# A change to a kernel

A Trainium2 kernel in Tile for eight cores. Each change is traced through the code before it is run; then its result is given, and at the end why.

## The inputs

From the reference program:

~~~python
D_MODEL = 1024
BATCH = 1
SEQ = 1024
DEPTH = 2
GRID_W = 64
N_MIXERS = 2
NA_HEADS = 16
NA_HEAD_DIM = D_MODEL // NA_HEADS
NA_KH = 8
NA_KW = 16
DA_HEADS = 8
DA_HEAD_DIM = D_MODEL // (2 * DA_HEADS)
Q_BLOCK = 128
T5_BUCKETS = 32
T5_MAX_DIST = 128
D_FF = 2816
CONV_WIDTH = 3
PLE_DIM = 256
N_NORMS = 5
N_A_LAYERS = (DEPTH + 1) // 2
N_B_LAYERS = DEPTH // 2
EPS = 1e-6
kernel_name = "hybrid_natten_diffattn_convglu_encoder"
_drawn_inputs = setup_float32
def setup_float32(seed: int = 0) -> dict:
    key = jax.random.key(0)
    ks = jax.random.split(key, 20)
    f32 = jnp.float32
    D, F = D_MODEL, D_FF
    nrm = lambda k, s: jax.random.normal(k, s, f32)
    return {
        'x': nrm(ks[0], (BATCH, SEQ, D)),
        'p': nrm(ks[1], (DEPTH, BATCH, SEQ, PLE_DIM)),
        'norm_g': 1.0 + 0.05 * nrm(ks[2], (DEPTH, N_NORMS, D)),
        'na_w_qkv': nrm(ks[3], (N_A_LAYERS, D, 3 * D)) * D ** -0.5,
        'na_rpb': 0.1 * nrm(ks[4], (N_A_LAYERS, NA_HEADS, 2 * NA_KH - 1, 2 * NA_KW - 1)),
        'na_w_o': nrm(ks[5], (N_A_LAYERS, D, D)) * D ** -0.5,
        'da_w_qkv': nrm(ks[6], (N_B_LAYERS, D, 3 * D)) * D ** -0.5,
        'da_lambda': 0.1 * nrm(ks[7], (N_B_LAYERS, 4, DA_HEAD_DIM)),
        'da_subln_g': 1.0 + 0.05 * nrm(ks[8], (N_B_LAYERS, 2 * DA_HEAD_DIM)),
        'da_w_o': nrm(ks[9], (N_B_LAYERS, D, D)) * D ** -0.5,
        't5_table': 0.1 * nrm(ks[10], (T5_BUCKETS, DA_HEADS)),
        'ffn_w_in': nrm(ks[11], (DEPTH, D, 2 * F)) * D ** -0.5,
        'ffn_conv_w': nrm(ks[12], (DEPTH, CONV_WIDTH, F)) * CONV_WIDTH ** -0.5,
        'ffn_conv_b': 0.02 * nrm(ks[13], (DEPTH, F)),
        'ffn_w_out': nrm(ks[14], (DEPTH, F, D)) * F ** -0.5,
        'ple_w_gate': nrm(ks[15], (DEPTH, D, D)) * D ** -0.5,
        'ple_w_proj': nrm(ks[16], (DEPTH, PLE_DIM, D)) * PLE_DIM ** -0.5,
    }
def setup_float32(seed=0):
    import zlib
    import numpy as np
    out = dict(_drawn_inputs(seed))
    spreads = {}
    factors = {'t5_table': 3.679, 'ffn_conv_b': 3.834}
    for name, (base, spread) in spreads.items():
        noise = np.random.default_rng([zlib.crc32(name.encode()), seed]).standard_normal(out[name].shape)
        drawn = base * np.exp(spread * noise) if base else spread * noise
        out[name] = __import__('jax').numpy.asarray(drawn.astype(out[name].dtype))
    for name, factor in factors.items():
        out[name] = (out[name] * factor).astype(out[name].dtype)
    return out
def setup_inputs():
    return {k: jnp.asarray(v).astype(jnp.bfloat16) for k, v in setup_float32(0).items()}
~~~

## The kernel

This version passes the check below. Parts that the changes do not touch are left out, as marked.

~~~python
from contextlib import ExitStack
import numpy as np
from concourse import bass, mybir
from concourse.libnrt import PhysicalAddress, get_dma_mask_from_physical, logical_to_physical_core_id
BF = mybir.dt.bfloat16
F32 = mybir.dt.float32
A = mybir.AluOpType
AF = mybir.ActivationFunctionType
GROUP = [list(range(8))]
D = 1024
NCH = 11
EPS = 1e-6
# ... lines 13 to 43 left out
def kernel(tc, ins, outs):
# ... lines 45 to 56 left out
    with ExitStack() as es:
# ... lines 58 to 61 left out
        wk = es.enter_context(tc.sbuf_pool(name="work", bufs=2))
        st = es.enter_context(tc.sbuf_pool(name="stat", bufs=3))
        xall = b16.tile([128, 8, 1024], BF, name="xall", tag="b16")
        wqkv0 = cp.tile([128, 8, 3, 128], BF, name="wqkv0")
        wqkv1 = cp.tile([128, 8, 3, 128], BF, name="wqkv1")
        ident = cp.tile([128, 128], BF, name="ident")
        flip = cp.tile([128, 128], BF, name="flip")
        mask = cp.tile([128, 64], BF, name="mask")
        prm = [cp.tile([128, 128], BF, name=f"prm{l}") for l in range(2)]
        neghalf = cp.tile([128, 8], F32, name="neghalf")
        def load_prm(l, eng):
            eng.dma_start(out=prm[l][88:128, :], in_=ins["norm_g"][l].rearrange("n (k p) -> (n k) p", p=128))
            eng.dma_start(out=prm[l][0:33, :], in_=ins["ffn_conv_w"][l].rearrange("t (j p) -> (t j) p", p=128))
            eng.dma_start(out=prm[l][33:44, :], in_=ins["ffn_conv_b"][l].rearrange("(j p) -> j p", p=128))
# ... lines 76 to 82 left out
        nc.gpsimd.memset(neghalf[:], -0.5)
        for t in range(4):
            nc.sync.dma_start(out=xall[:, t, :], in_=x_d[0, t * 128:(t + 1) * 128, :])
        nc.scalar.dma_start(out=ident[:], in_=identity_d[:, :])
# ... lines 87 to 94 left out
        tg = [wk.tile([128, 468], BF, name=f"tg{h}", tag="wT") for h in range(2)]
# ... lines 96 to 103 left out
        nc.sync.dma_start(out=flip[:], in_=flip_d[:, :])
        def make_table(h):
            a = tg[h][:, 0:64]
            win = bass.AP(tensor=a.tensor, offset=a.offset, ap=[list(a.ap[0]), [31, 14], [1, 64]])
            nc.gpsimd.tensor_tensor(out=te[:, h], in0=win,
                                    in1=mask[:].unsqueeze(1).to_broadcast([128, 14, 64]), op=A.add)
# ... lines 110 to 115 left out
        def load_gb(l):
            for i, n in enumerate((1, 3)):
# ... lines 118 to 120 left out
        def load_big(src, after=None):
# ... lines 122 to 128 left out
        def load_win(l, cols, after=None):
            t = wp.tile([128, 8, 256], BF, name="wff", tag="wff")
            hold(t, after)
            at = 0
            for c0, n in cols:
                nc.sync.dma_start(out=t[:, :, at:at + n],
                                  in_=ins["ffn_w_in"][l, :, bass.ds(par * 1408 + c0, n)]
                                  .rearrange("(k p) c -> p k c", p=128))
                at += n
            return t
        def load_wout(l, g, after=None):
# ... lines 140 to 146 left out
        def load_tail1(l, wo_src):
            w = {"val": {}, "gate": {}}
            w["wo"] = load_big(wo_src)
# ... lines 150 to 154 left out
        def load_in(l, w, lo, hi, after=None):
            for kind, g in (ORDER + (("x", 5),))[lo:hi]:
# ... lines 157 to 173 left out
        for j in range(3):
            load_qkv(wqkv1, ins["da_w_qkv"], j)
# ... lines 176 to 186 left out
        S32 = 1.0 / 32.0
        def sq_act(src, acc, scale=S32):
            n = src.shape[-1]
            jk = wk.tile([128, 1024], BF, name="jkA", tag="jkA", bufs=1)
            nc.scalar.activation(jk[:, 0:n], src, AF.Square, scale=scale, accum_out=acc)
        def sq_dve(src, acc, scale, init):
            n = src.shape[-1]
            jk = ap_.tile([128, 1024], BF, name="jkD", tag="pp")
            nc.vector.tensor_tensor_reduce(out=jk[:, 0:n], in0=src, in1=src, scale=scale, scalar=init,
                                           op0=A.mult, op1=A.add, accum_out=acc)
        def pow_sum(a, b):
            w = a.shape[-1]
            s = st.tile([128, w], F32, name="psum_", tag=f"psum{w}")
            nc.gpsimd.tensor_tensor(out=s[:], in0=a, in1=b, op=A.add)
            r = st.tile([128, w], F32, name="prs", tag=f"prs{w}")
            nc.gpsimd.tensor_tensor(out=r[:], in0=s[:], in1=neghalf[:, 0:w], op=A.pow)
            return r
        def pow_eps(a, eps):
            w = a.shape[-1]
            s = st.tile([128, w], F32, name="psum_", tag=f"psum{w}")
            nc.gpsimd.tensor_scalar(out=s[:], in0=a, scalar1=eps, scalar2=None, op0=A.add)
            r = st.tile([128, w], F32, name="prs", tag=f"prs{w}")
            nc.gpsimd.tensor_tensor(out=r[:], in0=s[:], in1=neghalf[:, 0:w], op=A.pow)
            return r
        prmT = []
        def make_prm(l, pt):
            nc.tensor.transpose(pt[:, 0:128], prm[l][:], ident[:])
            t = cp.tile([128, 128], F32, name=f"prmT{l}")
            nc.vector.tensor_copy(t[:], pt[:, 0:128])
# ... lines 216 to 218 left out
        def hilo(r, w):
            hi = st.tile([128, w], BF, name="hi", tag=f"hi{w}")
            nc.vector.tensor_copy(hi[:], r)
            lo = st.tile([128, w], BF, name="lo", tag=f"lo{w}")
            nc.vector.tensor_tensor(out=lo[:], in0=r, in1=hi[:], op=A.subtract)
            return hi, lo
        def spread(dst, hi, lo, w):
            for t in range(w):
                for n, x in enumerate((hi, lo)):
                    nc.tensor.matmul(dst[:, t, :], lhsT=x[:, t:t + 1].to_broadcast([128, 128]), rhs=ident[:],
# ... lines 229 to 231 left out
        def evac_q(dst, pq, rb):
            nc.vector.scalar_tensor_tensor(out=dst.rearrange("p (c j) -> p c j", j=128), in0=rev(pq), scalar=0.125,
                                           in1=rev(rb), op0=A.mult, op1=A.mult)
        QT = ap_.tile([128, 1024], BF, name="QT", tag="QT")
        KT = ap_.tile([128, 1024], BF, name="KT", tag="KT")
        V = ap_.tile([128, 8, 128], BF, name="V", tag="V")
        hT = b16.tile([128, 8, 1024], BF, name="hT", tag="b16")
        osend = ap_.tile([128, 8, 128], BF, name="osend0", tag="osend")
        def warm(p, n):
            for _ in range(n):
                tc.keep_in_program_order(nc.tensor.matmul(p[:, 0:512], lhsT=wz[:], rhs=wz[:].unsqueeze(1).to_broadcast([128, 4, 128]), start=True,
                                                          stop=True))
        class Nat:
            def __init__(self, c, tiles):
# ... lines 246 to 254 left out
                self.sm = st.tile([128, 2], F32, name="sm", tag="sm2")
            def scores(self):
                c, nk, k0 = self.c, self.nk, self.k0
                self.S = [self.tiles("S") for _ in range(2)]
# ... lines 259 to 263 left out
            def soft(self, h):
                nk = self.nk
                bias = ti[h][:] if self.joff is None else te[:, h, self.joff:self.joff + 8, :]
                sb = wk.tile([128, 576], F32, name="sb", tag="sb1")
                nm = st.tile([128, 1], F32, name="nm", tag="nm")
                nc.vector.tensor_tensor_reduce(out=sb[:, 0:nk], in0=self.S[h][:, 0:nk],
                                               in1=bias.rearrange("p r c -> p (r c)"), scale=-1.0, scalar=3.0e38,
                                               op0=A.add, op1=A.min, accum_out=nm[:])
                E = wk.tile([128, 576], BF, name="E", tag="E", bufs=2)
                nc.scalar.activation(E[:, 0:nk], sb[:, 0:nk], AF.Exp, bias=nm[:], scale=-1.0,
                                     accum_out=self.sm[:, h:h + 1])
                self.E[h] = E
            def turn(self, h, cpy):
                nk, E = self.nk, self.E[h]
                pt = self.tiles("pt")
                PT = wk.tile([128, 5, 128], BF, name="PT", tag="PT")
                nfull = nk // 128
                for j in range(nfull):
                    nc.tensor.transpose(pt[:, j * 128:(j + 1) * 128], E[:, j * 128:(j + 1) * 128], ident[:])
                if nk % 128:
                    nc.tensor.transpose(pt[0:64, 512:640], E[:, 512:576], ident[:])
                cpy(PT[:, 0:nfull, :], pt[:, 0:nfull * 128])
                if nk % 128:
                    cpy(PT[0:64, 4, :], pt[0:64, 512:640])
                self.PT[h] = PT
            def values(self):
# ... lines 290 to 301 left out
                rr = st.tile([128, 2], F32, name="rr", tag="rr")
                nc.vector.reciprocal(out=rr[:], in_=self.sm[:])
                o = wk.tile([128, 128], BF, name="o", tag="o")
                nc.vector.tensor_tensor(out=o[:].rearrange("p (h d) -> p h d", h=2),
                                        in0=po[:, 0:128].rearrange("p (h d) -> p h d", h=2),
                                        in1=rr[:].unsqueeze(2).to_broadcast([128, 2, 64]), op=A.mult)
                nc.tensor.matmul(po[:, 128:256], lhsT=o[:], rhs=flip[:], start=True, stop=True)
                nc.scalar.copy(osend[:, self.c, :], po[:, 128:256])
        with tc.psum_pool(name="psA", bufs=2, reuse_waits="tile") as ps:
            def trt(name="tr"):
                return ps.tile([128, 512], BF, name=name, tag="tr", bufs=2)
            def ft(name="f"):
                return ps.tile([128, 512], F32, name=name, tag="f", bufs=6)
            def tilesA(kind):
                return trt() if kind == "pt" else ft()
# ... lines 317 to 319 left out
            def squares(half):
                ss = st.tile([128, 4], F32, name="ss", tag="ss4")
                return ss
            def evac(k, half, pt):
                dst = hT[:, k, half * 512:(half + 1) * 512]
                if k % 2 == 0:
                    nc.scalar.activation(dst, pt[:], AF.Copy, scale=gcols(0, 0, k))
                else:
                    nc.vector.tensor_scalar(out=dst, in0=pt[:], scalar1=gcols(0, 0, k), scalar2=None, op0=A.mult)
            def turn_x(half, ks):
                for k in ks:
                    pt = trt()
                    for t4 in range(4):
                        nc.tensor.transpose(pt[:, t4 * 128:(t4 + 1) * 128],
                                            xall[:, half * 4 + t4, k * 128:(k + 1) * 128], ident[:])
                    evac(k, half, pt)
            def proj(half, j):
                sl = slice(half * 512, (half + 1) * 512)
                p = ft()
                for k in range(8):
                    nc.tensor.matmul(p[:], lhsT=wqkv0[:, k, j, :], rhs=hT[:, k, sl], start=(k == 0), stop=(k == 7))
                return p
            def projv(half):
                pv = ft()
                for t4 in range(4):
                    t = half * 4 + t4
# ... lines 346 to 349 left out
            def rnorm(half, ss):
                r = pow_eps(ss[:], EPS)
                hi, lo = hilo(r[:], 4)
                return r, hi, lo
            def spread_r(half, hi, lo):
                rb_p = ft()
                spread(rb_p[:].rearrange("p (t q) -> p t q", t=4), hi, lo, 4)
                rb = wk.tile([128, 512], F32, name="rb", tag="t2")
                nc.scalar.copy(rb[:], rb_p[:])
                return rb
            def evac_v(half, pv, r):
                for t4 in range(4):
                    nc.scalar.activation(V[:, half * 4 + t4, :], pv[:, t4 * 128:(t4 + 1) * 128], AF.Copy,
                                         scale=r[:, t4:t4 + 1])
            ss = st.tile([128, 4], F32, name="ss", tag="ss4")
            sq_act(xall[:, 0, :], ss[:, 0:1])
            sq_dve(xall[:, 1, :], ss[:, 1:2], 1.0 / D, 0.0)
            sq_act(xall[:, 2, :], ss[:, 2:3])
            turn_x(0, range(8))
            sq_dve(xall[:, 3, :], ss[:, 3:4], 1.0 / D, 0.0)
            pk = proj(0, 1)
            r, hi, lo = rnorm(0, ss)
            make_table(0)
            make_table(1)
            pq = proj(0, 0)
            rb = spread_r(0, hi, lo)
            nc.vector.tensor_tensor(out=KT[:, 0:512], in0=pk[:], in1=rb[:], op=A.mult)
            evac_q(QT[:, 0:512], pq[:], rb[:])
            pv = projv(0)
            evac_v(0, pv, r)
            ss = st.tile([128, 4], F32, name="ss", tag="ss4")
            turn_x(1, range(8))
            sq_act(xall[:, 4, :], ss[:, 0:1])
            sq_dve(xall[:, 5, :], ss[:, 1:2], 1.0 / D, 0.0)
# ... lines 384 to 387 left out
            pk = proj(1, 1)
            sq_act(xall[:, 6, :], ss[:, 2:3])
            sq_dve(xall[:, 7, :], ss[:, 3:4], 1.0 / D, 0.0)
            r, hi, lo = rnorm(1, ss)
# ... lines 392 to 396 left out
            n0.turn(1, nc.scalar.copy)
            pq = proj(1, 0)
# ... lines 399 to 401 left out
            rb = spread_r(1, hi, lo)
            nc.vector.tensor_tensor(out=KT[:, 512:1024], in0=pk[:], in1=rb[:], op=A.mult)
            evac_q(QT[:, 512:1024], pq[:], rb[:])
            n1.turn(0, nc.vector.tensor_copy)
            n1.turn(1, nc.scalar.copy)
# ... lines 407 to 409 left out
        with tc.psum_pool(name="psB", bufs=2, reuse_waits="tile") as ps:
            def tilesB(kind):
                if kind == "S":
                    return ps.tile([128, 576], F32, name="S", tag="S")
                if kind == "pt":
                    return ps.tile([128, 640], BF, name="pt", tag="pt")
# ... lines 416 to 420 left out
            for c in range(3, 9):
# ... lines 422 to 427 left out
                cur.turn(1, nc.scalar.copy)
# ... lines 429 to 432 left out
        def a2a(cc, sem, osend, orecv):
            inc = cc.remote_dma_broadcast_einops(orecv[:], osend[:], remote_sem=sem, rearrange="R p S f -> S p R f")
            cc.wait_inc(sem, inc, acquire=[orecv[:]])
        def swap(cc, sem, dst, src):
            for arm in tc.SwitchCoreId([mybir.EngineType.Pool], n=128):
                phys = arm.pa.phys
                pa = PhysicalAddress.from_phys(phys ^ 1)
                cc.remote_dma(dst, src, remote_sem=sem, pid=pa.pnc, routing_id=pa.rid,
                              dma_engine_mask=get_dma_mask_from_physical(phys, phys ^ 1))
            cc.wait_inc(sem, 16, acquire=[dst])
        def gather(cc, sem, dst, src):
            inc = cc.remote_dma_broadcast_einops(dst, src, remote_sem=sem, repeat="R p f -> S p R f")
            cc.wait_inc(sem, inc, acquire=[dst])
        def to_rank0(cc, sem, dst, src):
            for arm in tc.SwitchCoreId([mybir.EngineType.Pool], n=256):
# ... lines 448 to 451 left out
                cc.remote_dma(dst(rank), src, remote_sem=sem, pid=pa.pnc, routing_id=pa.rid,
                              dma_engine_mask=get_dma_mask_from_physical(phys, to))
                if rank == 0:
# ... lines 455 to 457 left out
                    cc.wait_inc(sem, n, acquire=[dst(r) for r in range(8)])
        def recv_bufs(l):
            b = {}
            b["o"] = ap_.tile([128, 8, 128], BF, name=f"orecv{l}", tag="orecv")
            b["h2"] = ap_.tile([128, 8, 130], BF, name=f"h2P{l}", tag="h2P")
            b["y"] = [ap_.tile([128, 512], BF, name=f"yr{l}{n}", tag=f"yr{n}") for n in range(2)]
            b["every"] = ap_.tile([128, 10, 16], BF, name=f"every{l}")
            nc.gpsimd.memset(b["every"][:], 0.0)
            return b, [b["o"][:], b["h2"][:], b["y"][0][:], b["y"][1][:], b["every"][:]]
        TT = cp.tile([128, 1920], BF, name="TT", tag="te")
        lamn = cp.tile([128, 1], F32, name="lamn")
        subg = cp.tile([128, 1], F32, name="subg")
        def layer1_prep(pt, y):
            make_prm(1, pt)
            brow = cp.tile([128, 4, 4], BF, name="brow")
            for n in range(4):
                nc.tensor.matmul(y[:, n * 4:n * 4 + 4], lhsT=oh[:, n::4], rhs=t5[:], start=True, stop=True)
            nc.vector.tensor_copy(brow[:].rearrange("p q n -> p n q"),
# ... lines 476 to 494 stand in the diff
            def b(self, name="b"):
                return self.ps.tile([128, 512], F32, name=name, tag="b", bufs=3)
            def tr(self, name="tr"):
                return self.ps.tile([128, 1024], BF, name=name, tag="tr", bufs=2)
            def ppart(self):
                W = self.W
                pT = wk.tile([128, 2, 128], BF, name="pT", tag="pT", bufs=1)
                pt = self.tr()
                for k in range(2):
                    nc.tensor.transpose(pt[:, k * 128:(k + 1) * 128], W["p"][:, k * 128:(k + 1) * 128], ident[:])
                nc.scalar.copy(pT[:], pt[:, 0:256])
                pp = ap_.tile([128, 1024], BF, name="pp", tag="pp")
                self.pp = pp
                for n in range(2):
                    y = self.b()
                    for k in range(2):
# ... lines 511 to 530 stand in the diff
                g = gb[l][0]
                a2a(self.cc, self.sems[0], self.osend, B["o"])
                hO = ap_.tile([128, 8, 130], BF, name=f"h2O{l}", tag="h2O")
                nc.gpsimd.memset(hO[:, :, 0:1], 0.0)
# ... lines 535 to 562 stand in the diff
                    self.evac4(pts[n], l, 2, n, lambda k, m: hO[:, k:k + m, 1:129])
            def evac4(self, pt, l, norm, n, dst):
                k = n * 4
                for i in range(2):
                    nc.scalar.activation(dst(k + i, 1), pt[:, i * 128:(i + 1) * 128].unsqueeze(1), AF.Copy,
                                         scale=gcols(l, norm, k + i))
                nc.vector.tensor_tensor(out=dst(k + 2, 2), in0=pt[:, 256:512].rearrange("p (k t) -> p k t", k=2),
                                        in1=gcols(l, norm, k + 2, 2).unsqueeze(2).to_broadcast([128, 2, 128]),
                                        op=A.mult)
            def share(self):
                l, hO, hP, every = self.l, self.hO, self.B["h2"], self.B["every"]
                edges = ap_.tile([128, 16], BF, name=f"edges{l}")
                ev = edges[:].rearrange("p (k e) -> p k e", e=2)
                swap(self.cc, self.sems[1], hP[:], hO[:])
# ... lines 577 to 587 left out
            def ffn(self):
                l, W, hO, hP, B = self.l, self.W, self.hO, self.B["h2"], self.B
                x1 = self.x1
                vals = {}
                def do_val(g, sides):
# ... lines 593 to 595 left out
                    for i in range(2 if g < 5 else 1):
                        for s in sides:
                            for k in range(8):
                                nc.tensor.matmul(v[:, i, s, :], lhsT=W["val"][2 * g + i][:, k, :],
                                                 rhs=(hO, hP)[s][:, k, 1:129], start=(k == 0), stop=(k == 7))
                gv = ap_.tile([128, NCH, 2, 128], BF, name="gv", tag="gv")
# ... lines 602 to 605 left out
                load_tail2(l, W, hP[0:1, 0, 1:2])
# ... lines 607 to 609 left out
                for g in range(6):
# ... lines 611 to 613 left out
                    t2 = wk.tile([128, 2, 2, 128], F32, name="t2", tag="t2")
                    for i in range(n):
                        j = 2 * g + i
                        pg = self.b("pg")[:, 0:260].rearrange("p (s t) -> p s t", s=2)
                        for s in range(2):
                            for k in range(8):
                                nc.tensor.matmul(pg[:, s, :], lhsT=W["gate"][j][:, k, :], rhs=(hO, hP)[s][:, k, :],
                                                 start=(k == 0), stop=(k == 7))
                        t0 = wk.tile([128, 2, 128], F32, name="t0", tag="t0")
                        nc.scalar.activation(t0[:], pg[:, :, 1:129], AF.Identity, scale=P[:, 11 + j:12 + j],
                                             bias=P[:, 33 + j:34 + j])
                        t1 = wk.tile([128, 2, 128], F32, name="t1", tag="t1")
                        nc.vector.scalar_tensor_tensor(out=t1[:], in0=pg[:, :, 0:128], scalar=P[:, j:j + 1],
                                                       in1=t0[:], op0=A.mult, op1=A.add)
                        nc.vector.scalar_tensor_tensor(out=t2[:, i], in0=pg[:, :, 2:130],
                                                       scalar=P[:, 22 + j:23 + j], in1=t1[:], op0=A.mult, op1=A.add)
                    ge = wk.tile([128, 2, 2, 128], BF, name="ge", tag="ge")
                    nc.scalar.activation(ge[:, 0:n], t2[:, 0:n], AF.Gelu_apprx_tanh)
                    v = vals[g][:].rearrange("p (i s t) -> p i s t", i=2, s=2)
# ... lines 633 to 678 stand in the diff
                y = self.b("yg")
                for k in range(8):
                    nc.tensor.matmul(y[:, 0:256], lhsT=h4T[:, k, :], rhs=self.W["plegate"][k // 2][:, k % 2, s],
                                     start=(k == 0), stop=(k == 7))
                th = wk.tile([128, 256], BF, name="th", tag="t0")
                nc.scalar.activation(th[:], y[:, 0:256], AF.Tanh, scale=r4[:])
                u = wk.tile([128, 256], BF, name="u", tag="t1")
                nc.vector.tensor_tensor(out=u[:], in0=th[:], in1=self.pp[:, s], op=A.mult)
                nc.vector.tensor_tensor(out=dst, in0=u[:], in1=x2p[:, s], op=A.add)
                return u
        osend1 = ap_.tile([128, 8, 128], BF, name="osend1", tag="osend")
        QT1 = ap_.tile([128, 1024], BF, name="QT1", tag="QT")
        KT1 = ap_.tile([128, 1024], BF, name="KT1", tag="KT")
        V1 = ap_.tile([128, 8, 128], BF, name="V1", tag="V")
# ... lines 693 to 695 left out
        with tc.psum_pool(name="psT0", bufs=1, reuse_waits="tile") as ps:
            with tc.collective(replica_groups=GROUP, shared_outs=sh0, sems=5) as cc:
                T = Tail(0, W0, osend, xres, cc, cc.sems, B0, ps)
                T.project()
                layer1_prep(T.tr(), T.b())
                h4T, r4, x2p = T.ffn()
            B1, sh1 = recv_bufs(1)
            xg = b16.tile([128, 4, 8, 256], BF, name="xg", tag="b16")
# ... lines 704 to 707 left out
            cc = es_cc.enter_context(tc.collective(replica_groups=GROUP,
                                                   shared_outs=sh1 + [xg[:], rg3[:], fin[:]], sems=14))
            xb3 = wk.tile([128, 1024], BF, name="xb3", tag="h", bufs=4)
            x3 = ap_.tile([128, 1024], F32, name="x30", tag="xA")
            ss4 = st.tile([128, 4], F32, name="ssq", tag="ss4")
            us = []
            for q in range(4):
                s = slice(q * 256, (q + 1) * 256)
                us.append(T.ple(q, h4T, r4, x2p, xb3[:, s]))
                pt = T.tr()
                for i in range(2):
                    k = 2 * q + i
                    nc.tensor.transpose(pt[:, i * 128:(i + 1) * 128], xb3[:, k * 128:(k + 1) * 128], ident[:])
                for i in range(2):
                    k = 2 * q + i
                    nc.scalar.activation(h1T[:, k, :], pt[:, i * 128:(i + 1) * 128], AF.Copy, scale=gcols(1, 0, k))
# ... lines 724 to 730 stand in the diff
            load_in(1, W1, 3, 11, rg[0:1, 0:1])
            load_gb(1)
# ... lines 733 to 758 stand in the diff
                        nc.tensor.matmul(pv[t // 4][:, (t % 4) * 128:(t % 4) * 128 + 128],
                                         lhsT=xg[:, q, t, kk * 128:(kk + 1) * 128], rhs=wqkv1[:, k, 2, :],
                                         start=(k == 0 and t % 4 == 0), stop=(k == 7 and t % 4 == 3))
            for t in range(8):
                nc.scalar.activation(V1[:, t, :], pv[t // 4][:, (t % 4) * 128:(t % 4) * 128 + 128], AF.Copy,
                                     scale=rg[:, t:t + 1])
        with tc.psum_pool(name="psI", bufs=1, reuse_waits="tile") as ps:
            class Dif:
                def __init__(self, i):
                    self.i = i
                    self.E, self.dg, self.sm = [None, None], [None, None], [None, None]
                def scores(self):
                    i = self.i
                    self.S = [ps.tile([128, 1024], F32, name="S", tag="S", bufs=2) for _ in range(2)]
                    for n in range(2):
                        for m in range(2):
                            nc.tensor.matmul(self.S[m][:, n * 512:(n + 1) * 512],
                                             lhsT=QT1[m * 64:(m + 1) * 64, i * 128:(i + 1) * 128],
                                             rhs=KT1[m * 64:(m + 1) * 64, n * 512:(n + 1) * 512], start=True,
                                             stop=True)
                def mx(self, m):
                    i = self.i
                    self.sb = wk.tile([128, 1024], F32, name="sb1", tag="sb1")
                    self.nm = st.tile([128, 1], F32, name="nm", tag="nm")
                    nc.vector.tensor_tensor_reduce(out=self.sb[:], in0=self.S[m][:],
                                                   in1=TT[:, 896 - 128 * i:1920 - 128 * i], scale=-1.0, scalar=3.0e38,
                                                   op0=A.add, op1=A.min, accum_out=self.nm[:])
                def exp(self, m):
                    e = wk.tile([128, 1024], BF, name="e", tag="h", bufs=4)
                    sm = st.tile([128, 1], F32, name="sm", tag="sm")
                    nc.scalar.activation(e[:], self.sb[:], AF.Exp, bias=self.nm[:], scale=-1.0, accum_out=sm[:])
                    self.E[m], self.sm[m] = e, sm
                def diag(self, m):
# ... lines 792 to 801 stand in the diff
                    pw = ps.tile([128, 8, 128], F32, name="pw", tag="pw")
                    for j in range(8):
                        for m in range(2):
# ... lines 805 to 811 stand in the diff
                        nc.tensor.matmul(self.po[:], lhsT=self.wT[:, j, :], rhs=V1[:, j, :], start=(j == 0),
                                         stop=(j == 7))
                    ss = st.tile([128, 1], F32, name="sso", tag="sso")
                    sq_act(self.po[:], ss[:], float(128 ** -0.5))
                    self.r = pow_eps(ss[:], EPS)
                def send(self):
                    o = wk.tile([128, 128], BF, name="o", tag="o")
                    nc.vector.tensor_scalar(out=o[:], in0=self.po[:], scalar1=self.r[:], scalar2=None, op0=A.mult)
                    pot = ps.tile([128, 128], BF, name="pot", tag="pot")
                    nc.tensor.transpose(pot[:], o[:], ident[:])
                    nc.vector.tensor_scalar(out=osend1[:, self.i, :], in0=pot[:], scalar1=subg[:], scalar2=None,
                                            op0=A.mult)
            prev = None
# ... lines 825 to 841 left out
        with tc.psum_pool(name="psT1", bufs=1, reuse_waits="tile") as ps:
            T = Tail(1, W1, osend1, x3, cc, cc.sems[5:10], B1, ps)
            T.project()
            h4T, r4, x2p = T.ffn()
            xf = ap_.tile([128, 1024], BF, name="xf", tag="xres")
            for q in range(4):
                s = slice(q * 256, (q + 1) * 256)
                T.ple(q, h4T, r4, x2p, xf[:, s])
# ... lines 850 to 853 left out
~~~

## The check

Each version is built for the chip and then run in the instruction-level simulator with its race detector on. The run must end, and the outputs must be finite and agree with the reference within bounds. A version can fail by a data race, a semaphore race, a deadlock, NaN or inf, wrong values, a read of memory that it has not written, or a refusal by the build. The simulator fills memory that was never written with NaN and refuses most reads of bytes that still belong to an earlier tile. Tile gives a tile its slot at its first write; tiles of one tag take their slots in the order in which the code first writes them, while other ready work may be reordered; a deadlock over slots is found when the kernel is built.

## Change 1, to the kernel above

~~~diff
--- before.py
+++ after.py
@@ -476,19 +476,20 @@
                                   y[:, 0:16].rearrange("p (n q) -> p n q", n=4))
             nc.sync.dma_start(out=t5_s[0, 0:2048].rearrange("(q p n) -> p q n", q=4, n=4), in_=brow[:])
             nc.sync.dma_start(out=TT[:], in_=bass.AP(tensor=t5_s, offset=0, ap=[[1, 128], [1, 1920]]))
-            sl_ = st.tile([128, 2], F32, name="sl", tag="sl")
+            sl_ = st.tile([128, 2], F32, name="sl", tag="sl", bufs=1)
             lj = wk.tile([128, 64], F32, name="lj", tag="lj", bufs=1)
             for i in range(2):
                 nc.vector.tensor_tensor_reduce(out=lj[:], in0=lam[:, 2 * i, :], in1=lam[:, 2 * i + 1, :], scale=1.0,
                                                scalar=0.0, op0=A.mult, op1=A.add, accum_out=sl_[:, i:i + 1])
-            el = st.tile([128, 2], F32, name="el", tag="el")
+            el = st.tile([128, 2], F32, name="el", tag="el", bufs=1)
             nc.scalar.activation(el[:], sl_[:], AF.Exp)
             nc.vector.tensor_tensor(out=lamn[:], in0=el[:, 1:2], in1=el[:, 0:1], op=A.subtract)
             nc.vector.tensor_scalar(out=lamn[:], in0=lamn[:], scalar1=-LAMBDA_INIT, scalar2=None, op0=A.add)
             nc.vector.tensor_scalar(out=subg[:], in0=sg[:], scalar1=1.0 - LAMBDA_INIT, scalar2=None, op0=A.mult)
+        PARTS = (slice(0, 512), slice(512, 768), slice(768, 1024))
         class Tail:
             def __init__(self, l, W, osend, res, cc, sems, B, ps):
-                self.l, self.W, self.osend, self.res = l, W, osend, res
+                self.l, self.W, self.osend, self.res0 = l, W, osend, res
                 self.cc, self.sems, self.B, self.ps = cc, sems, B, ps
             def a(self, name="a"):
                 return self.ps.tile([128, 512], F32, name=name, tag="a", bufs=3)
@@ -511,20 +512,42 @@
                         nc.tensor.matmul(y[:], lhsT=pT[:, k, :], rhs=W["proj"][:, k, n * 512:(n + 1) * 512],
                                          start=(k == 0), stop=(k == 1))
                     nc.scalar.activation(pp[:, n * 512:(n + 1) * 512], y[:], AF.Copy, scale=0.5)
-            def norm_first(self, y, g):
-                self.tmp = wk.tile([128, 1024], F32, name="tmp", tag="sb1")
-                self.ss = st.tile([128, 2], F32, name="ssn", tag="ssn")
-                sq_act(y[:], self.ss[:, 0:1])
-                self.sse = st.tile([128, 1], F32, name="sse", tag="sse")
-                nc.gpsimd.tensor_scalar(out=self.sse[:], in0=self.ss[:, 0:1], scalar1=EPS, scalar2=None, op0=A.add)
-                nc.vector.tensor_tensor(out=self.tmp[:, 0:512], in0=y[:], in1=g[:, 0:512], op=A.mult)
-            def norm_second(self, y, g):
-                sq_act(y[:], self.ss[:, 1:2])
-                nc.vector.tensor_tensor(out=self.tmp[:, 512:1024], in0=y[:], in1=g[:, 512:1024], op=A.mult)
-                return pow_sum(self.sse[:], self.ss[:, 1:2])
-            def add(self, outt, r, res, n):
-                s = slice(n * 512, (n + 1) * 512)
-                nc.vector.scalar_tensor_tensor(out=outt[:, s], in0=self.tmp[:, s], scalar=r[:], in1=res[:, s],
+            def begin(self, res, ssr):
+                self.tmp = wk.tile([128, 1024], BF, name="tmp", tag="sb1")
+                self.sy, self.s1, self.s2 = [st.tile([128, 3], F32, name=f"sn{i}", tag=f"sn{i}", bufs=1) for i in range(3)]
+                self.res, self.ssr = res, ssr
+            def part(self, i, y, g):
+                s = PARTS[i]
+                n = s.stop - s.start
+                sq_act(y[:, 0:n], self.sy[:, i:i + 1])
+                nc.vector.tensor_tensor(out=self.tmp[:, s], in0=y[:, 0:n], in1=g[:, s], op=A.mult)
+                jk = wk.tile([128, 512], BF, name="jkP", tag="sb1")
+                nc.vector.tensor_tensor_reduce(out=jk[:, 0:n], in0=self.res[:, s], in1=self.tmp[:, s], scale=2.0 / D,
+                                               scalar=0.0, op0=A.mult, op1=A.add, accum_out=self.s1[:, i:i + 1])
+                sq_act(self.tmp[:, s], self.s2[:, i:i + 1])
+                if i == 1:
+                    hs = st.tile([128, 4], F32, name="hs", tag="hs", bufs=1)
+                    self.h1, self.h2, self.hy, self.he = [hs[:, i:i + 1] for i in range(4)]
+                    add = nc.gpsimd.tensor_tensor
+                    add(out=self.hy, in0=self.sy[:, 0:1], in1=self.sy[:, 1:2], op=A.add)
+                    nc.gpsimd.tensor_scalar(out=self.he, in0=self.hy, scalar1=EPS, scalar2=None, op0=A.add)
+                    add(out=self.h1, in0=self.s1[:, 0:1], in1=self.s1[:, 1:2], op=A.add)
+                    add(out=self.h2, in0=self.s2[:, 0:1], in1=self.s2[:, 1:2], op=A.add)
+            def factor(self):
+                self.r = pow_sum(self.he, self.sy[:, 2:3])
+                return self.r
+            def total(self):
+                r = self.r
+                tt = st.tile([128, 4], F32, name="tt", tag="tt", bufs=1)
+                a, b, c, d = [tt[:, i:i + 1] for i in range(4)]
+                add = nc.vector.tensor_tensor
+                add(out=a, in0=self.h2, in1=self.s2[:, 2:3], op=A.add)
+                add(out=b, in0=self.h1, in1=self.s1[:, 2:3], op=A.add)
+                nc.vector.scalar_tensor_tensor(out=c, in0=a, scalar=r[:], in1=b, op0=A.mult, op1=A.add)
+                nc.vector.scalar_tensor_tensor(out=d, in0=c, scalar=r[:], in1=self.ssr, op0=A.mult, op1=A.add)
+                return d
+            def add(self, outt, res, s):
+                nc.vector.scalar_tensor_tensor(out=outt[:, s], in0=self.tmp[:, s], scalar=self.r[:], in1=res[:, s],
                                                op0=A.mult, op1=A.add)
             def project(self):
                 l, W, B = self.l, self.W, self.B
@@ -535,28 +558,34 @@
                 nc.gpsimd.memset(hO[:, :, 129:130], 0.0)
                 x1 = ap_.tile([128, 1024], F32, name=f"x1{l}", tag=("xA", "xB")[l])
                 self.x1, self.hO = x1, hO
-                py = [self.a() for _ in range(2)]
-                for n in range(2):
+                res = self.res0
+                ssr = st.tile([128, 1], F32, name="ssr", tag="ssr", bufs=1)
+                sqr = st.tile([128, 1], F32, name="sqr", tag="sqr", bufs=1)
+                sq_act(res[:], sqr[:])
+                nc.gpsimd.tensor_scalar(out=ssr[:], in0=sqr[:], scalar1=EPS, scalar2=None, op0=A.add)
+                self.begin(res, ssr[:])
+                self.ppart()
+                for i, s in enumerate(PARTS):
+                    y = self.a()
                     for k in range(8):
-                        nc.tensor.matmul(py[n][:], lhsT=B["o"][:, k, :],
-                                         rhs=W["wo"][k // 2][:, k % 2, n * 512:(n + 1) * 512],
-                                         start=(k == 0), stop=(k == 7))
-                    if n == 0:
-                        self.norm_first(py[0], g)
-                r = self.norm_second(py[1], g)
-                ss = st.tile([128, 2], F32, name="ssx", tag="ssx")
-                sse = st.tile([128, 1], F32, name="sse", tag="sse")
-                for n in range(2):
-                    self.add(x1, r, self.res, n)
-                    sq_act(x1[:, n * 512:(n + 1) * 512], ss[:, n:n + 1])
-                nc.gpsimd.tensor_scalar(out=sse[:], in0=ss[:, 0:1], scalar1=EPS, scalar2=None, op0=A.add)
-                r2 = pow_sum(sse[:], ss[:, 1:2])
-                self.ppart()
+                        nc.tensor.matmul(y[:, 0:s.stop - s.start], lhsT=B["o"][:, k, :],
+                                         rhs=W["wo"][k // 2][:, k % 2, s], start=(k == 0), stop=(k == 7))
+                    self.part(i, y, g)
+                self.factor()
+                ss1 = self.total()
+                r2 = st.tile([128, 1], F32, name="r2", tag="r2", bufs=1)
+                nc.gpsimd.tensor_tensor(out=r2[:], in0=ss1, in1=neghalf[:, 0:1], op=A.pow)
+                self.ss1 = ss1
+                for s in PARTS:
+                    self.add(x1, res, s)
                 h = wk.tile([128, 1024], BF, name="hn", tag="h", bufs=4)
                 pts = [self.tr(), self.tr()]
                 for n in range(2):
                     s = slice(n * 512, (n + 1) * 512)
-                    nc.vector.tensor_scalar(out=h[:, s], in0=x1[:, s], scalar1=r2[:], scalar2=None, op0=A.mult)
+                    if n == 0:
+                        nc.scalar.activation(h[:, s], x1[:, s], AF.Copy, scale=r2[:])
+                    else:
+                        nc.vector.tensor_scalar(out=h[:, s], in0=x1[:, s], scalar1=r2[:], scalar2=None, op0=A.mult)
                     for k4 in range(4):
                         k = n * 4 + k4
                         nc.tensor.transpose(pts[n][:, k4 * 128:(k4 + 1) * 128], h[:, k * 128:(k + 1) * 128], ident[:])
@@ -633,46 +662,52 @@
                     nc.vector.tensor_tensor(out=gv[:, 2 * g:2 * g + n], in0=v[:, 0:n], in1=ge[:, 0:n], op=A.mult)
                     if g + 3 < 6:
                         do_val(g + 3, (0, 1))
-                def wout(py, s, n, stop):
+                def wout(py, side, s, stop):
                     for j in range(NCH):
-                        nc.tensor.matmul(py[:], lhsT=gv[:, j, s, :],
-                                         rhs=W["out"][j // 2][:, j % 2, n * 512:(n + 1) * 512],
+                        nc.tensor.matmul(py[:, 0:s.stop - s.start], lhsT=gv[:, j, side, :],
+                                         rhs=W["out"][j // 2][:, j % 2, s],
                                          start=(j == 0), stop=(stop and j == NCH - 1))
                 xh = ap_.tile([128, 1024], F32, name=f"xh{l}", tag="xC")
                 nc.vector.tensor_tensor(out=xh[:], in0=x1[:], in1=self.pp[:], op=A.add)
                 ys = [ap_.tile([128, 512], BF, name=f"ys{l}{n}", tag=f"ys{n}") for n in range(2)]
                 for n in range(2):
                     yP = self.b("yP")
-                    wout(yP, 1, n, True)
+                    wout(yP, 1, slice(n * 512, (n + 1) * 512), True)
                     nc.scalar.copy(ys[n][:], yP[:])
                     swap(self.cc, self.sems[3 + n], B["y"][n][:], ys[n][:])
                 g = gb[l][1]
-                py = [self.a() for _ in range(2)]
-                for n in range(2):
-                    wout(py[n], 0, n, False)
-                    nc.tensor.matmul(py[n][:], lhsT=ident[:], rhs=B["y"][n][:], start=False, stop=True)
-                    if n == 0:
-                        self.norm_first(py[0], g)
-                r = self.norm_second(py[1], g)
-                xb = wk.tile([128, 1024], BF, name="xb", tag="h", bufs=4)
+                x1b = wk.tile([128, 1024], BF, name="x1b", tag="h", bufs=4)
+                nc.vector.tensor_copy(x1b[:], x1[:])
                 h4T = ap_.tile([128, 8, 128], BF, name=f"h4T{l}", tag="hkT")
                 x2p = ap_.tile([128, 1024], F32, name=f"x2{l}", tag=("xB", "xA")[l])
-                pts = [self.tr(), self.tr()]
-                ss = st.tile([128, 2], F32, name="ssx", tag="ssx")
-                sse = st.tile([128, 1], F32, name="sse", tag="sse")
+                self.begin(x1, self.ss1)
+                for i, s in enumerate(PARTS):
+                    y = self.a()
+                    n, at = s.start // 512, s.start % 512
+                    m = s.stop - s.start
+                    wout(y, 0, s, False)
+                    nc.tensor.matmul(y[:, 0:m], lhsT=ident[:], rhs=B["y"][n][:, at:at + m], start=False, stop=True)
+                    self.part(i, y, g)
+                r = self.factor()
+                dr = wk.tile([128, 128], BF, name="dr", tag="o")
+                nc.vector.tensor_scalar(out=dr[:], in0=ident[:], scalar1=r[:], scalar2=None, op0=A.mult)
                 for n in range(2):
-                    self.add(xb, r, x1, n)
-                for n in range(2):
+                    pt = self.b("xT")
                     for k4 in range(4):
                         k = n * 4 + k4
-                        nc.tensor.transpose(pts[n][:, k4 * 128:(k4 + 1) * 128], xb[:, k * 128:(k + 1) * 128], ident[:])
-                    self.evac4(pts[n], l, 4, n, lambda k, m: h4T[:, k:k + m, :])
-                for n in range(2):
-                    sq_act(xb[:, n * 512:(n + 1) * 512], ss[:, n:n + 1], 2.0 * S32)
-                nc.gpsimd.tensor_scalar(out=sse[:], in0=ss[:, 0:1], scalar1=4.0 * EPS, scalar2=None, op0=A.add)
-                r4 = pow_sum(sse[:], ss[:, 1:2])
-                for n in range(2):
-                    self.add(x2p, r, xh, n)
+                        ks = slice(k * 128, (k + 1) * 128)
+                        nc.tensor.matmul(pt[:, k4 * 128:(k4 + 1) * 128], lhsT=x1b[:, ks], rhs=ident[:], start=True,
+                                         stop=False)
+                        nc.tensor.matmul(pt[:, k4 * 128:(k4 + 1) * 128], lhsT=self.tmp[:, ks], rhs=dr[:],
+                                         start=False, stop=True)
+                    self.evac4(pt, l, 4, n, lambda k, m: h4T[:, k:k + m, :])
+                ss2 = self.total()
+                s4 = st.tile([128, 1], F32, name="s4", tag="s4", bufs=1)
+                nc.gpsimd.tensor_scalar(out=s4[:], in0=ss2, scalar1=4.0, scalar2=None, op0=A.mult)
+                r4 = st.tile([128, 1], F32, name="r4", tag="r4", bufs=1)
+                nc.gpsimd.tensor_tensor(out=r4[:], in0=s4[:], in1=neghalf[:, 0:1], op=A.pow)
+                for s in PARTS:
+                    self.add(x2p, xh, s)
                 return h4T, r4, x2p
             def ple(self, q, h4T, r4, x2p, dst):
                 s = slice(q * 256, (q + 1) * 256)
@@ -724,7 +759,7 @@
                 gather(cc, cc.sems[q], xg[:, q], h1T[:, 2 * q:2 * q + 2, :].rearrange("p k t -> p (k t)"))
                 sq_act(xb3[:, s], ss4[:, q:q + 1])
                 nc.vector.tensor_tensor(out=x3[:, s], in0=us[q][:], in1=x2p[:, s], op=A.add)
-            st1 = st.tile([128, 1], F32, name="st1", tag="st1")
+            st1 = st.tile([128, 1], F32, name="st1", tag="st1", bufs=1)
             nc.vector.tensor_reduce(out=st1[:], in_=ss4[:], axis=mybir.AxisListType.X, op=A.add)
             rown = pow_eps(st1[:], EPS)
             gather(cc, cc.sems[4], rg3[:], rown[:])
@@ -733,26 +768,38 @@
             pq = [T.a("pq") for _ in range(2)]
             pk = [T.b("pk") for _ in range(2)]
             pv = [T.a("pv0"), T.b("pv1")]
+            rb1 = wk.tile([128, 1024], F32, name="rb1", tag="sb1")
+            def qk(q, kk, j, dst, half):
+                k = 2 * q + kk
+                nc.tensor.matmul(dst[half][:], lhsT=wqkv1[:, k, j, :],
+                                 rhs=xg[:, q, 4 * half:4 * half + 4, kk * 128:(kk + 1) * 128],
+                                 start=(k == 0), stop=(k == 7))
             for q in range(4):
-                for kk in range(2):
-                    k = 2 * q + kk
-                    for j, dst in ((1, pk), (0, pq)):
-                        for half in range(2):
-                            nc.tensor.matmul(dst[half][:], lhsT=wqkv1[:, k, j, :],
-                                             rhs=xg[:, q, 4 * half:4 * half + 4, kk * 128:(kk + 1) * 128],
-                                             start=(k == 0), stop=(k == 7))
-                if q == 3:
+                if q == 2:
                     hi, lo = hilo(rg, 8)
-                    rb1 = wk.tile([128, 1024], F32, name="rb1", tag="sb1")
+                    je = st.tile([128, 1], F32, name="je", tag="je", bufs=1)
+                    nc.scalar.activation(je[:], lo[:, 0:1], AF.Exp)
                     for half in range(2):
                         rbp = T.ps.tile([128, 512], F32, name="rbp", tag="tr", bufs=2)
                         spread(rbp[:].rearrange("p (t q) -> p t q", t=4), hi[:, 4 * half:4 * half + 4],
                                lo[:, 4 * half:4 * half + 4], 4)
                         nc.scalar.copy(rb1[:, half * 512:(half + 1) * 512], rbp[:])
-                    for half in range(2):
+                if q < 3:
+                    for kk in range(2):
+                        for j, dst in ((1, pk), (0, pq)):
+                            for half in range(2):
+                                qk(q, kk, j, dst, half)
+                else:
+                    for j, dst in ((1, pk), (0, pq)):
+                        for half in range(2):
+                            for kk in range(2):
+                                qk(q, kk, j, dst, half)
+                    for j, half in ((1, 0), (1, 1), (0, 0), (0, 1)):
                         s = slice(half * 512, (half + 1) * 512)
-                        nc.vector.tensor_tensor(out=KT1[:, s], in0=pk[half][:], in1=rb1[:, s], op=A.mult)
-                        evac_q(QT1[:, s], pq[half][:], rb1[:, s])
+                        if j == 1:
+                            nc.vector.tensor_tensor(out=KT1[:, s], in0=pk[half][:], in1=rb1[:, s], op=A.mult)
+                        else:
+                            evac_q(QT1[:, s], pq[half][:], rb1[:, s])
                 for t in range(8):
                     for kk in range(2):
                         k = 2 * q + kk
@@ -792,10 +839,11 @@
                     r = st.tile([128, 1], F32, name="r", tag="r")
                     nc.vector.reciprocal(out=r[:], in_=self.sm[m][:])
                     d = wk.tile([128, 128], BF, name="d", tag="d", bufs=4)
+                    eng = nc.vector if self.i == 7 and m == 1 else nc.gpsimd
                     if m == 0:
-                        nc.gpsimd.tensor_scalar(out=d[:], in0=flip[:], scalar1=r[:], scalar2=None, op0=A.mult)
+                        eng.tensor_scalar(out=d[:], in0=flip[:], scalar1=r[:], scalar2=None, op0=A.mult)
                     else:
-                        nc.gpsimd.tensor_scalar(out=d[:], in0=flip[:], scalar1=r[:], scalar2=lamn[:], op0=A.mult,
+                        eng.tensor_scalar(out=d[:], in0=flip[:], scalar1=r[:], scalar2=lamn[:], op0=A.mult,
                                                 op1=A.mult)
                     self.dg[m] = d
                 def combine(self):
@@ -805,7 +853,11 @@
                             nc.tensor.matmul(pw[:, j, :], lhsT=self.E[m][:, j * 128:(j + 1) * 128],
                                              rhs=self.dg[m][:], start=(m == 0), stop=(m == 1))
                     self.wT = wk.tile([128, 8, 128], BF, name="wT", tag="wT")
-                    nc.scalar.copy(self.wT[:], pw[:])
+                    if self.i < 6:
+                        nc.scalar.copy(self.wT[:], pw[:])
+                    else:
+                        nc.vector.tensor_copy(self.wT[:, 0:4], pw[:, 0:4])
+                        nc.scalar.copy(self.wT[:, 4:8], pw[:, 4:8])
                 def values(self):
                     self.po = ps.tile([128, 128], F32, name="po", tag="po")
                     for j in range(8):
~~~

### Trace

1. Hunks in order.
 - `sl` and `el` take `bufs=1` in `st`; `PARTS` is added; `self.res` becomes `self.res0`.
 - `norm_first`, `norm_second` and the old `add` give way to `begin`, `part`, `factor`, `total` and a new `add`. Tags: `sb1` in `wk` (`tmp`, now BF, and `jkP`); `sn0`, `sn1`, `sn2`, `hs`, `tt` in `st`, each `bufs=1`.
 - `project` gains `ssr` and `sqr`, moves `ppart` forward and runs three parts through `a` banks. `r2` comes from `total`, `self.ss1` is kept, and half of `h` goes to ScalarE.
 - `ffn`: `wout` takes a slice; `x1b` (tag `h`), three parts, `dr` (tag `o`), matmuls into `b` tiles in place of transposes, a second `total`, then `s4` and `r4`.
 - `st1` takes `bufs=1`.
 - Layer 1 projection: `rb1` is named earlier, the spread moves to q=2, `je` is added, and q=3 is reordered.
 - `Dif`: the last `diag` moves to VectorE, and the `wT` copy is split for i of 6 and 7.

2. `sl` and `el`. `layer1_prep` is called once, in psT0. One tile of each tag is created, so one slot serves. Closed.

3. Does `jkP` contend with the live `tmp` for two `sb1` slots? `tmp` is first written in part 0 by `nc.vector.tensor_tensor(out=self.tmp[:, s], ...)` and takes one slot. `jkP` of part 0 takes the other and has one accessor, the reduce. `jkP` of part 1 needs that slot back, and its release depends only on that finished reduce. Part 2 goes the same way. `tmp` stays until `add(x1, res, s)`, and no `sb1` tile that precedes that `add` needs a third slot. Sizes: `tmp` is 2048 bytes per partition and `jkP` 1024, both under the 4096 of `sb`. Closed.

4. Arithmetic of `project`. With x1 = res + r·tmp, the mean square is ssr + r·(2/D)·sum(res·tmp) + r²·sum(tmp²)/D. The code gives `a` = h2 + s2[2], `b` = h1 + s1[2], `c` = a·r + b and `d` = c·r + ssr, with EPS inside ssr. `sq_act` scales by 1/32 before squaring, so 1/1024. Widths are 512, 256, 256. The sums for i=0 and 1 are formed at i=1 and column 2 is added later. The comprehension variable `i` in `hs[:, i:i + 1]` is local to the comprehension. Each column is written before it is read. The identity holds.

5. Slot lifetimes of the `bufs=1` tags across `project` and `ffn`, in one `Tail`.
 - `sn0`: the project tile's last read is `pow_sum(self.he, self.sy[:, 2:3])`. The ffn tile's first write is part 0 there, later, so the slot is free by then.
 - `sn1` and `sn2`: last read in the first `total`. The next first write is in ffn. Free.
 - `hs`: `he` is last read by `factor`, `h1` and `h2` by `total`. The next first write is at i=1 in ffn. Free.
 - `ssr`: read by the first `total` only. `r2` is read by the two `h` writes.

6. `tt` returns a column of itself, so who reads it last? In `project`: `ss1 = self.total()` gives `d = tt[:, 3:4]`, and `self.ss1 = ss1` stores it. In `ffn`: `self.begin(x1, self.ss1)` makes `self.ssr` that column of the first `tt`. The second `total` then executes
 `tt = st.tile([128, 4], F32, name="tt", tag="tt", bufs=1)`
 and, in order, writes `a`, `b`, `c`, `d` of the second tile. The fourth line is `nc.vector.scalar_tensor_tensor(out=d, in0=c, scalar=r[:], in1=self.ssr, ...)`, which reads the first `tt`.

7. Dependencies for that tag, with one slot. The second tile gets its slot at its first write, `add(out=a, in0=self.h2, ...)`. The slot belongs to the first tile until all its accessors are done, and the last of these is the `d` instruction. `d` reads `c`, which reads `a`. So `a` waits for `d` to release the slot, and `d` waits for `a`. Can another order help? The data chain a, c, d fixes the order, so reordering other ready work changes nothing. Does the pool's `bufs=3` apply? The call states `bufs=1` for the tag, as `jkA` does in a two-slot pool. Could `self.ss1` be a copy? It is the AP itself; no instruction copies it. Could `self.ssr` be reassigned between? The only `begin` in the printed ffn passes `self.ss1`. The cycle stands, on every core, already in layer 0.

8. Banks and operands of the ffn matmuls. `y = self.a()` is [128, 512] F32, one bank; a 256-wide part uses half of it. `pt = self.b("xT")` holds four 128-column groups, each with `start=True` then `stop=True` before the next begins. The PSUM page of the Trainium skill says a `first_mm` clears bits across the bank but not data, so finished columns keep their values. `lhsT=self.tmp[:, ks]`, `dr`, `x1b` and `ident` are all BF. The result is x1ᵀ plus tmpᵀ·diag(r), as `h4T` needs. Closed.

9. Engines of the new operands. GpSimd takes only `st` tiles, all in SBUF. Its operands `hy`, `he`, `h1`, `h2`, `ssr` and `s4` never come from PSUM. Each new VectorE instruction has at most one PSUM tensor input (`y` with `g`, `pot`, `pw`). No refusal appears there.

10. The r4 scale: `s4` = 4·(mean + EPS), matching the former `2.0 * S32` and `4.0 * EPS`. Closed.

11. Layer 1 projection. `rb1` is first written at q=2 and read at q=3; `rg`, whose lines are left out, is only used earlier than before. `rbp` takes `tr` slots, two of them, each read by its `nc.scalar.copy`. `pk`, `pq` and `pv` fill three `a` and three `b` slots, as before. At q=3 each `dst` gets k=6 then k=7, so `stop` is on the last. `je` is written and never read.

12. `Dif`: the split `wT` copy writes 0:4 from VectorE and 4:8 from ScalarE. `pw` is 4096 bytes per partition, two banks, so each half is its own bank. No collision.

13. Weighing. Everything else examined closes; one fault is certain on every schedule: the single `tt` slot is asked for by a tile whose own last result needs the old tile in that slot. Slot deadlocks are found when the kernel is built, before any value is computed. The forecast is a deadlock at the second `total` of layer 0.

Verdict before the run: it deadlocks (chance of passing: 4 in 100).

### Result

The version deadlocked.

~~~text
concourse.bass_interp.DeadlockException: Deadlock detected!
Tile tt_2090 (needed by I-2091, InstTensorTensor from kernel.py::544) is waiting for a slot of tag 'tt' (without tag= or offset=, a tile's tag is its name) of pool 'stat' (bufs=1); all of that tag's slots are held by tt_1014.
Tile yg_2188 (needed by I-2189, InstMatmult from kernel.py::716) is waiting for a slot of tag 'b' of pool 'psT0' (bufs=3); all of that tag's slots are held by yg_2116, yg_2140, yg_2164.
If the tiles on a line above must be live at the same time, raise bufs= for their tag or give some of them another tag.
Core 0, ins I-2093, InstTensorScalarPtr from kernel.py::546 deadlocked waiting for instruction I-2091, InstTensorTensor from kernel.py::544 to complete in instruction I-2093
Core 0, ins I-2093, InstTensorScalarPtr from kernel.py::546 deadlocked waiting for instruction I-2092, InstTensorTensor from kernel.py::545 to complete in instruction I-2093
Core 0, ins I-2094, InstTensorScalarPtr from kernel.py::547 deadlocked waiting for instruction I-2093, InstTensorScalarPtr from kernel.py::546 to complete in instruction I-2094
Core 0, ins I-2096, InstTensorScalarPtr from kernel.py::706 deadlocked waiting for instruction I-2094, InstTensorScalarPtr from kernel.py::547 to complete in instruction I-2096
Core 0, ins I-2098, InstTensorTensor from kernel.py::708 deadlocked waiting for instruction I-2096, InstTensorScalarPtr from kernel.py::706 to complete in instruction I-2098
Core 0, ins I-2126, InstActivation from kernel.py::719 deadlocked waiting for instruction I-2098, InstTensorTensor from kernel.py::708 to complete in instruction I-2126
Core 0, ins I-2128, InstTensorTensor from kernel.py::721 deadlocked waiting for instruction I-2126, InstActivation from kernel.py::719 to complete in instruction I-2128
Core 0, ins I-2129, InstTensorTensor from kernel.py::722 deadlocked waiting for instruction I-2128, InstTensorTensor from kernel.py::721 to complete in instruction I-2129
[cut]
~~~

## Trying a fix

Steps 6 and 7 found this. `tt_2090` at I-2091 (line 544, `a`) waits for the one slot held by `tt_1014`, whose last reader is I-2094 (line 547, `d`), behind I-2093. The `yg` line follows from it through I-2098. The message is cut.

~~~diff
--- before.py
+++ after.py
@@ -539,5 +539,5 @@
             def total(self):
                 r = self.r
-                tt = st.tile([128, 4], F32, name="tt", tag="tt", bufs=1)
+                tt = st.tile([128, 4], F32, name="tt", tag="tt", bufs=2)
                 a, b, c, d = [tt[:, i:i + 1] for i in range(4)]
                 add = nc.vector.tensor_tensor
~~~

Two `tt` tiles are live at once, and two slots hold them. The layer 1 `project` tile takes the slot whose last read was the layer 0 second `d`, so no later cycle forms. The other `bufs=1` tiles end before their next first write. The extra slot costs 16 bytes per partition before padding. What remains is what the deadlock hid: bf16 rounding of `tmp`, accumulation order in the `xT` banks, and left-out lines. These seem small risks. Chance of passing: 88 in 100.

The patched version passed the check.

The run confirms that a second `tt` slot cures the fault, and no other fault that the check finds was hidden behind it; the patched version was not run on a chip. The patch adds no ordering and gives up only the `bufs=1` of this tag. Copying the column kept in `self.ss1` to a tile of another tag would be another place to mend. The other hunks passed together, so none is proven alone.

## Why change 1 failed

The deciding rule comes from Tile: a slot returns only after all accessors of its tile, and a later read through a view such as `self.ss1` is one of them. Before the change no view of a statistics tile went from `project` into `ffn`: each formed its own sums in new `ssx` and `sse` tiles, whose calls named no `bufs` and so had the pool's 3.

On a chip. The build stops while the instructions are being ordered, so no program exists and nothing reaches a chip.

The trace in hindsight. The forecast was right. Step 7 decided it, with step 6 supplying the late reader.

Three details are false, and none bears on the forecast. Step 3 gives `sb` 4096 bytes: the tile named `sb` in `Nat.soft` is 576 F32 elements, 2304 bytes, and the 4096 belong to `rb1` and to the tile named `sb1` in `Dif`; `tmp` and `jkP` are smaller than either. Step 9 says that GpSimd takes only `st` tiles, but the `pow` instructions also read `neghalf`, a `cp` tile, which GpSimd already read before the change. Step 9 also lists `pot` among the inputs of new VectorE instructions, but the instruction in `send` that reads `pot` is in no hunk.

The result settles that `bufs=1` on the call overrides the pool's 3, since the message prints bufs=1 for the tag. That no reordering escapes the cycle follows from the data chain a, c, d rather than from this one run. Step 11 rested partly on left-out lines for `rg`; the failing build stopped before that could be tested, and the patched version passes with that use at q=2.

To carry over. When a change gives a tile tag fewer slots, check whether any read of an earlier tile, through a stored view or directly, depends on the first write of the later tile that must take its slot.
